# A change to a kernel

A Trainium2 kernel in raw Bass. Each change is traced through the code before it is run; then its result is given, and at the end why.

## The inputs

From the reference program:

~~~python
D_MODEL = 1024
BATCH = 1
SEQ = 2048
DEPTH = 1
D_MIX = D_MODEL
D_A = D_MIX // 4
D_B = D_MIX // 4
D_C = D_MIX // 2
A_HEADS = 4
A_HEAD_DIM = D_A // A_HEADS
SGU_CHUNK = 128
CONV_WIDTH = 31
C_HEADS = 4
C_HEAD_DIM = D_C // C_HEADS
HGRN_CHUNK = 64
LN_EPS = 1e-5
DEEPNORM_ALPHA = (2 * DEPTH) ** 0.25
DEEPNORM_BETA = (8 * DEPTH) ** -0.25
SPLIT_SIZES = (D_A, D_A, D_A, D_B, D_B, D_B, D_C, D_C, D_C, D_C)
D_IN = 3 * D_A + 3 * D_B + 4 * D_C
_first_inputs = first_inputs
_narrow_inputs = first_inputs
D_MIX_2 = D_MODEL
POOL_WINDOWS = (2, 4, 8, 16)
N_POOL_GROUPS = len(POOL_WINDOWS)
POOL_WIDTH = D_MIX_2 // 4
POOL_GROUP = POOL_WIDTH // N_POOL_GROUPS
DIFF_WIDTH = D_MIX_2 // 2
DIFF_HEAD_DIM = 64
DIFF_HEADS = DIFF_WIDTH // (2 * DIFF_HEAD_DIM)
SB_WIDTH = D_MIX_2 - POOL_WIDTH - DIFF_WIDTH
SB_HEAD_DIM = 64
SB_HEADS = SB_WIDTH // SB_HEAD_DIM
D_IN_2 = POOL_WIDTH + 3 * DIFF_WIDTH + 3 * SB_WIDTH
D_FF = -(-(8 * D_MODEL) // (3 * 256)) * 256
Q_BLOCK = 128
def setup_inputs(seed=0):
    out = dict(first_inputs(seed))
    for name, value in second_inputs(seed + 1).items():
        if name != "x":
            out[name + "_2"] = value
    return out
def setup_inputs(seed=0):
    import zlib
    import numpy as np
    out = dict(_drawn_inputs(seed))
    spreads = {}
    factors = {'lam_q2_2': 64.0, 'lam_k2_2': 64.0}
    for name, (base, spread) in spreads.items():
        noise = np.random.default_rng([zlib.crc32(name.encode()), seed]).standard_normal(out[name].shape)
        drawn = base * np.exp(spread * noise) if base else spread * noise
        out[name] = __import__('jax').numpy.asarray(drawn.astype(out[name].dtype))
    for name, factor in factors.items():
        out[name] = (out[name] * factor).astype(out[name].dtype)
    return out
~~~

## The kernel

This version passes the check below. Parts that the changes do not touch are left out, as marked.

~~~python
import math
from contextlib import ExitStack
import concourse.bass as bass
from concourse import mybir
F32 = mybir.dt.float32
F32R = mybir.dt.float32r
ALU = mybir.AluOpType
ACT = mybir.ActivationFunctionType
AX = mybir.AxisListType
P = 128
S = 2048
D = 1024
# ... lines 13 to 22 left out
    def wait(self, back=0):
# ... lines 24 to 44 left out
C_HEADS = 4
LEVELS = 7
# ... lines 47 to 70 left out
    before = [[] for _ in jobs]
# ... lines 72 to 136 left out
        self.bank = [c.enter_context(nc.psum_tensor(f"bank{n}", [P, TG], F32)) for n in range(BANKS)]
# ... lines 138 to 140 left out
def front(nc, sems, d, a, xT, w1, w2, x1, uT, qk_hi, qk_lo, vC, h1T, y1C):
# ... lines 142 to 144 left out
    HALF = [1 << n for n in range(LEVELS)]
# ... lines 146 to 170 left out
    with ExitStack() as c:
# ... lines 172 to 177 left out
        w_in, w_hi, w_lo, x_in, x_hi, x_lo, ident, bank = d.w_in, d.w_hi, d.w_lo, d.x_in, d.x_hi, d.x_lo, d.ident, d.bank
# ... lines 179 to 197 left out
        hg_q, hg_f, hg_v, hg_g = ([sb(f"hg_{m}{n}", [P, C_HEADS, P]) for n in range(2)] for m in "qfvg")
        hg_qd, hg_k, hg_scores, hg_vp, hg_kp, hg_state, hg_o = (
            sb(f"hg_{m}", [P, C_HEADS, P]) for m in ("qd", "k", "scores", "vp", "kp", "state", "o"))
        hg_decay = [sb(f"hg_decay{m}", [P, C_HEADS, P // (2 * m)]) for m in HALF]
        hg_mask = sb("hg_mask", [P, LEVELS, P])
        hg_ms = sb("hg_ms", [P, C_HEADS])
        lb_in, lb, one_less_lb, norm = (sb(n, [P, C_HEADS]) for n in ("lb_in", "lb", "one_less_lb", "norm"))
        minus_half, eps_in = sb("minus_half", [P, 4]), sb("eps_in", [P, 1])
        s_ps, t_ps, o_ps = (ps(f"hg_{n}_ps", [P, C_HEADS, P]) for n in "sto")
# ... lines 207 to 223 left out
        scores_ready, scores_read, v_turned, v_copied, k_turned, k_copied = (
            sem(f"hg_{n}") for n in ("scores_ready", "scores_read", "v_turned", "v_copied", "k_turned", "k_copied"))
        o_ready, kv_ready, state_ready, ms_ready, o_scaled, o_turned, y_ready, y_stored = (
            sem(f"hg_{n}") for n in ("o_ready", "kv_ready", "state_ready", "ms_ready", "o_scaled", "o_turned", "y_ready", "y_stored"))
# ... lines 228 to 269 left out
        def gpsimd(gp):
# ... lines 271 to 276 left out
            gp.memset(hg_mask[:, :, :], 1.0).then_inc(consts, 1)
            at = 3
            for n, m in enumerate(HALF):
                view = hg_mask[:, n, :].rearrange("p (j u) -> p j u", u=2 * m)
# ... lines 281 to 292 left out
            def hgrn_unit(n, step):
# ... lines 294 to 306 left out
                elif 2 <= step < 2 + LEVELS:
                    j, m = step - 2, HALF[step - 2]
                    gp.wait_ge(scores_ready, n * 8 + j + 2)
                    gp.wait_ge(k_ready, n * 8 + j + 1)
                    if j == 0:
                        whole = f[:, :, :].rearrange("p h (j a) -> p h j a", a=2)[:, :, :, 1]
                        kv = hg_k[:, :, :].rearrange("p h (j a) -> p h j a", a=2)[:, :, :, 0]
                        gp.tensor_tensor(kv, kv, whole, ALU.mult).then_inc(k_ready, 1)
                    else:
                        whole = hg_decay[j - 1][:, :, :].rearrange("p h (j a) -> p (h j) a", a=2)[:, :, 1]
                        kv = hg_k[:, :, :].rearrange("p h (j a u) -> p (h j) a u", a=2, u=m)[:, :, 0, :]
                        gp.tensor_tensor(kv, kv, whole.unsqueeze(2).to_broadcast([P, C_HEADS * P // (2 * m), m]), ALU.mult).then_inc(k_ready, 1)
# ... lines 319 to 337 left out
        def sync(sp):
# ... lines 339 to 375 left out
            def load_constants(step):
                if step == 0:
                    sp.dma_start(h[0][:, 0:A_HEADS * P].rearrange("p (h s) -> p h s", s=P), a["sgu_w"].rearrange("h t s -> t h s")).then_inc(sg_w_loaded, 16)
                    for head in range(A_HEADS):
                        at = slice(head % 2 * A_DIM, (head % 2 + 1) * A_DIM)
                        sp.dma_start(sg_bias[at, head // 2, :], a["sgu_b"][head, :].partition_broadcast(A_DIM)).then_inc(const_loads, 16)
# ... lines 382 to 386 left out
                                     allow_slow_non_contiguous=True).then_inc(const_loads, 16)
                elif step == 2:
                    for tile, v in ((cv_bias[:, :], "conv_b"), (cv_vec[:, 0, :], "conv_ln_g"), (cv_vec[:, 1, :], "conv_ln_b"),
                                    (lb_in[:, :], "hgrn_lb"), (norm[:, :], "hgrn_norm_g")):
                        sp.dma_start(tile, a[v].rearrange("(k p) -> p k", p=P), allow_slow_non_contiguous=True).then_inc(const_loads, 16)
                else:
                    for tile, v in ((ln_g, "post_ln_g"), (ln_b, "post_ln_b"), (n1_g, "norm1_g_2")):
                        sp.dma_start(tile[:, :], a[v].partition_broadcast(P)).then_inc(const_loads, 16)
            def begin(j):
                if j + 3 < J:
                    load_chunk(j + 3)
                if j < J and jobs[j][0] == "m1" and jobs[j][1] % 2 == 0:
                    load_residual(jobs[j][2])
            for k in range(2):
                load_x(0, k)
                load_chunk(k)
            for k in range(2, KB):
                load_x(0, k)
            load_chunk(2)
            y1_tiles, v_tiles = y1C.rearrange("t p k s -> p t k s"), vC.rearrange("t p b f -> p t b f")
            def unit(kind, *of):
                if kind == "leave":
                    leave(sp)
                elif kind == "begin":
                    begin(*of)
                elif kind == "const_load":
                    load_constants(*of)
                elif kind == "low":
                    j, = of
                    if 1 <= j <= J:
                        store(j - 1)
                    if j >= 2 and kinds[j - 2] == "v":
                        store_v(j - 2)
                elif kind == "x_load":
                    n, k = of
                    if x_free(x_loads[n]):
                        sp.wait_ge(job_done, x_free(x_loads[n]))
                    load_x(n, k)
                elif kind == "sg_load":
                    g, = of
                    all_stored(sp, P1B * g + 6)
                    if g:
                        sp.wait_ge(sg_stored, 32 * g)
                    t = slice(g * TG, (g + 1) * TG)
                    for tile, at in ((sg_u, 0), (sg_v, 2), (sg_gate, 4)):
                        sp.dma_start(tile, h1_rows[:, at:at + 2, t]).then_inc(sg_loaded, 16)
                elif kind == "sg" and of[1] == 3:
                    g = of[0]
                    sp.wait_ge(sg_y, g + 1)
                    for b in range(2):
                        sp.dma_start(y1_tiles[:, g * 4:g * 4 + 4, b, :], sg_v[:, b, :].rearrange("p (q s) -> p q s", s=P)).then_inc(sg_stored, 16)
                elif kind == "cv_load":
                    g, = of
                    all_stored(sp, P1B * g + 12)
                    if g:
                        sp.wait_ge(cv_stored, 32 * g)
                        sp.wait_ge(cv_done, g)
                    t = slice(g * TG, (g + 1) * TG)
                    sp.dma_start(cv_h[:, :, PAD:], h1_rows[:, 6:8, t]).then_inc(cv_loaded, 16)
                    sp.dma_start(cv_glu, h1_rows[:, 8:10, t]).then_inc(cv_loaded, 16)
                    sp.dma_start(cv_gate, h1_rows[:, 10:12, t]).then_inc(cv_loaded, 16)
                elif kind == "cv_norm" and of[1] == 2:
                    g = of[0]
                    sp.wait_ge(cv_y, g + 1)
                    for b in range(2):
                        sp.dma_start(y1_tiles[:, g * 4:g * 4 + 4, 2 + b, :], cv_glu[:, b, :].rearrange("p (q s) -> p q s", s=P)).then_inc(cv_stored, 16)
                elif kind == "hg_load":
                    n, = of
                    all_stored(sp, P1B * (n // 4 + 1))
                    if n >= 2:
                        sp.wait_ge(y_stored, 16 * (n - 1))
                    t = slice(n * P, (n + 1) * P)
                    for tile, at in ((hg_f, 16), (hg_v, 20), (hg_q, 12), (hg_g, 24)):
                        sp.dma_start(tile[n % 2][:, :, :], h1_rows[:, at:at + 4, t]).then_inc(hg_loaded[n % 2], 16)
                elif kind == "hg" and of[1] == 12:
                    n = of[0]
                    sp.wait_ge(y_ready, n + 1)
                    sp.dma_start(y1C[n][:, 4:8, :], hg_g[n % 2][:, :, :]).then_inc(y_stored, 16)
                elif kind == "ln" and of[1] == 2:
                    t = of[0]
# ... lines 467 to 472 stand in the diff
                if j >= BANKS:
                    bank_taken(pe, j - BANKS)
            def multiply(j, first, stop):
                x, slot, to = operand[j], j % SLOTS, bank[j % BANKS]
                for k in range(first, stop):
                    if j == first_of[x]:
                        if x in LN_OPERANDS:
                            pe.wait_ge(n1_lo, LN_OPERANDS[x] * 4 + 4)
                        else:
                            pe.wait_ge(x_lo_done, load_of[x] * KB + k + 1)
                    pe.matmul(to[:, :], w_hi[slot][:, k, :], x_hi[x % 2][:, k, :], start=k == 0, stop=False)
                    pe.matmul(to[:, :], w_hi[slot][:, k, :], x_lo[x % 2][:, k, :], start=False, stop=False)
                    m = pe.matmul(to[:, :], w_lo[slot][:, k, :], x_hi[x % 2][:, k, :], start=False, stop=k == KB - 1)
                    if k == KB - 1:
                        m.then_inc(job_done, 1)
            def gating_unit(g, step):
                if step == 0:
                    pe.wait_ge(sg_loaded, 48 * (g + 1))
                    if g:
                        pe.wait_ge(cv_scaled, g)
                    for q in range(4):
                        for b in range(2):
                            m = pe.transpose(c_ps[q // 2][:, q % 2 * 2 * P + b * P:q % 2 * 2 * P + (b + 1) * P], sg_v[:, b, q * P:(q + 1) * P], ident[:, :])
                    m.then_inc(sg_turned, 1)
                if step < 3:
                    return
                pe.wait_ge(sg_normed, g + 1)
                pe.wait_ge(sg_w_ready, 1)
                for b in range(2):
                    for q in range(4):
                        for half in range(2):
                            head = b * 2 + half
                            m = pe.matmul(c_ps[b][half * A_DIM:(half + 1) * A_DIM, q * P:(q + 1) * P],
                                          sg_vn[:, q, head * A_DIM:(head + 1) * A_DIM], sg_wT[:, head, :], start=True, stop=True)
                m.then_inc(sg_mixed, 1)
            def conv_norm(g, step):
                if step == 2:
                    return
                if step == 0:
                    pe.wait_ge(cv_done, g + 1)
                    pe.wait_ge(sg_y, g + 1)
                else:
                    pe.wait_ge(cv_sq, g + 1)
                for b in range(2):
                    m = pe.matmul(c_ps[step][:, :], cv_ones[:, :], (cv_sum if step == 0 else cv_glu)[:, b, :], start=b == 0, stop=b == 1)
                m.then_inc(cv_mean if step == 0 else cv_var, 1)
            def hgrn_unit(n, step):
                f, q_in, v = hg_f[n % 2], hg_q[n % 2], hg_v[n % 2]
                if step == 0:
                    pe.wait_ge(hg_loaded[n % 2], 64 * (n // 2 + 1))
                    if n:
                        pe.wait_ge(y_ready, n)
                    for head in range(C_HEADS):
                        m = pe.transpose(t_ps[:, head, :], v[:, head, :], ident[:, :])
                    m.then_inc(v_turned, 1)
                elif step < 2 + LEVELS:
                    j = step - 1
# ... lines 530 to 541 stand in the diff
                    pe.wait_ge(v_copied, n + 1)
                    for head in range(C_HEADS):
                        m = pe.transpose(t_ps[:, head, :], hg_k[:, head, :], ident[:, :])
                    m.then_inc(k_turned, 1)
                elif step == 10:
                    pe.wait_ge(scores_read, n * 8 + 8)
                    pe.wait_ge(q_ready, n * 8 + 8)
                    pe.wait_ge(k_copied, n + 1)
                    if n:
                        pe.wait_ge(state_ready, n)
                        pe.wait_ge(o_scaled, n)
                    for head in range(C_HEADS):
                        pe.matmul(o_ps[:, head, :], hg_scores[:, head, :], hg_vp[:, head, :], start=True, stop=False)
                        m = pe.matmul(o_ps[:, head, :], hg_qd[:, head, :], hg_state[:, head, :], start=False, stop=True)
                    m.then_inc(o_ready, 1)
                    for head in range(C_HEADS):
                        m = pe.matmul(t_ps[:, head, :], hg_kp[:, head, :], hg_vp[:, head, :], start=True, stop=True)
                    m.then_inc(kv_ready, 1)
                elif step == 12:
                    pe.wait_ge(o_scaled, n + 1)
                    pe.wait_ge(state_ready, n + 1)
                    for head in range(C_HEADS):
                        m = pe.transpose(t_ps[:, head, :], hg_o[:, head, :], ident[:, :])
                    m.then_inc(o_turned, 1)
            def norm_unit(t, step):
                if step == 3:
                    pe.wait_ge(h_ready, t + 1)
                    if t:
                        pe.wait_ge(n1_lo, t)
                    else:
                        pe.wait_ge(cv_scaled, NTG)
                    for k in range(KB):
                        m = pe.transpose(c_ps[k // 4][:, k % 4 * P:(k % 4 + 1) * P], h[t % 2][:, k * P:(k + 1) * P], ident[:, :])
                    m.then_inc(h_turned, 1)
            def turn_v(j):
                pe.wait_ge(act_out, act_count[j + 1])
                for t in range(4):
                    m = pe.transpose(bank[j % BANKS][:, t * P:(t + 1) * P], res[result_at[j] % RES][:, t * P:(t + 1) * P], ident[:, :])
                m.then_inc(v_turned_out, 1)
            def unit(kind, *of):
                if kind == "leave":
                    leave(pe)
                elif kind == "consts" and of[0] == 0:
                    pe.wait_ge(consts, 2)
                    pe.wait_ge(sg_w_loaded, 16)
                    for head in range(A_HEADS):
                        m = pe.transpose(s_ps[:, head, :], h[0][:, head * P:(head + 1) * P], ident[:, :])
                    m.then_inc(sg_w_turned, 1)
                elif kind == "begin" and of[0] < J:
                    begin(*of)
                elif kind == "bank":
                    bank_taken(pe, *of)
                elif kind == "mm":
                    multiply(*of)
                elif kind == "turn_v":
                    turn_v(*of)
                elif kind == "sg":
                    gating_unit(*of)
                elif kind == "cv_norm":
                    conv_norm(*of)
                elif kind == "hg":
                    hgrn_unit(*of)
                elif kind == "ln":
                    norm_unit(*of)
            return unit
        def scalar(act):
            def high_chunk(j):
                act.wait_ge(w_loaded[j % 2], 16 * (j // 2 + 1))
                if j >= SLOTS:
                    act.wait_ge(job_done, j - SLOTS + 1)
                act.activation(w_hi[j % SLOTS][:, :, :], w_in[j % 2][:, :, :], COPY).then_inc(w_hi_done, 1)
            def high_x(n):
                x = x_loads[n // KB]
                act.wait_ge(x_loaded[n % KB], 16 * (n // KB + 1))
                act.activation(x_hi[x % 2][:, n % KB, :], x_in[x % 2][:, n % KB, :], COPY).then_inc(x_hi_done, 1)
            def evacuate(j):
                stage_, _, b = jobs[j]
                n = result_at[j]
                act.wait_ge(job_done, j + 1)
                result_free(act, n)
# ... lines 622 to 639 left out
            def hgrn_unit(n, step):
                f, g = hg_f[n % 2], hg_g[n % 2]
                if step == 0:
# ... lines 643 to 645 left out
                    for head in range(C_HEADS):
                        m = act.activation(f[:, head, :], f[:, head, :], ACT.Identity, scale=one_less_lb[:, head:head + 1], bias=lb[:, head:head + 1])
# ... lines 648 to 651 left out
                    act.activation(hg_k[:, :, :], f[:, :, :], COPY, scale=-1.0, bias=1.0).then_inc(k_ready, 1)
                    for head in range(C_HEADS):
                        m = act.activation(g[:, head, :], g[:, head, :], COPY, scale=norm[:, head:head + 1])
# ... lines 655 to 663 left out
                elif step == 11:
                    act.wait_ge(kv_ready, n + 1)
                    if n:
                        act.wait_ge(o_scaled, n)
                    for head in range(C_HEADS):
                        m = act.activation(hg_kp[:, head, :], o_ps[:, head, :], ACT.Square, scale=P ** -0.5, accum_out=hg_ms[:, head:head + 1])
# ... lines 670 to 711 left out
        def vector(dve):
# ... lines 713 to 731 left out
                    dve.tensor_tensor(res[(n + 1) % RES][:, :].bitcast(F32R), bank[(j - 1) % BANKS][:, :], res[n % RES][:, :], ALU.subtract).then_inc(qk_out, 1)
                if j >= 2 and kinds[j - 2] == "v":
                    n = result_at[j - 2] + 1
                    dve.wait_ge(v_turned_out, v_count[j - 1])
                    result_free(dve, n)
                    dve.tensor_copy(res[n % RES][:, :], bank[(j - 2) % BANKS][:, :]).then_inc(v_out, 1)
            def gating_unit(g, step):
                vt = [c_ps[q // 2][:, q % 2 * 2 * P:(q % 2 + 1) * 2 * P] for q in range(4)]
                if step == 0:
                    dve.wait_ge(sg_turned, g + 1)
                    for q in range(4):
                        me.done(dve.bn_stats(sg_stats[:, q, :], vt[q]))
                    me.wait()
                    for q in range(4):
                        me.done(dve.bn_aggr(sg_mv[:, q, :], sg_stats[:, q, :]))
                    me.wait()
                    dve.tensor_copy(sg_rstd[:, :], sg_mv[:, :, 1]).then_inc(sg_var, 1)
                    return
                if step == 1:
                    dve.wait_ge(sg_rooted, g + 1)
                    for q in range(4):
                        me.done(dve.tensor_scalar(sg_vn[:, q, :], vt[q], sg_mv[:, q, 0:1], sg_rstd[:, q:q + 1], ALU.subtract, ALU.mult))
                    return
                if step == 2:
                    me.wait()
                    me.done(dve.tensor_tensor(sg_vn, sg_vn, sg_gain[:, :].unsqueeze(1).to_broadcast([P, 4, 2 * P]), ALU.mult))
                    me.wait()
                    dve.tensor_tensor(sg_vn, sg_vn, sg_shift[:, :].unsqueeze(1).to_broadcast([P, 4, 2 * P]), ALU.add).then_inc(sg_normed, 1)
                    return
                me.done(dve.tensor_tensor(sg_u, sg_u, sg_gate, ALU.mult))
                dve.wait_ge(sg_mixed, g + 1)
                for b in range(2):
                    me.done(dve.tensor_tensor(sg_v[:, b, :].rearrange("p (q t) -> p q t", t=P), c_ps[b][:, :].rearrange("p (q t) -> p q t", t=P),
                                              sg_bias[:, b, :].unsqueeze(1).to_broadcast([P, 4, P]), ALU.add))
                me.wait()
                dve.tensor_tensor(sg_v, sg_v, sg_u, ALU.mult).then_inc(sg_y, 1)
            def conv_taps(g, j):
                me.wait()
                for b in range(2):
                    seen = cv_h[:, b, j:j + TG]
                    if j == 0:
                        m = me.done(dve.tensor_scalar(cv_sum[:, b, :], seen, cv_taps[:, b, 0:1], cv_bias[:, b:b + 1], ALU.mult, ALU.add))
                    else:
                        m = me.done(dve.scalar_tensor_tensor(cv_sum[:, b, :], seen, cv_taps[:, b, j:j + 1], cv_sum[:, b, :], ALU.mult, ALU.add))
                if j == TAPS - 1:
                    me.wait()
                    dve.tensor_copy(cv_h[:, :, 0:PAD], cv_h[:, :, TG:TG + PAD]).then_inc(cv_done, 1)
            def conv_norm(g, step):
                if step == 0:
                    dve.wait_ge(cv_mean, g + 1)
                    dve.tensor_tensor(cv_sum, cv_sum, c_ps[0][:, :].unsqueeze(1).to_broadcast([P, 2, TG]), ALU.subtract).then_inc(cv_centred, 1)
                elif step == 1:
                    dve.wait_ge(cv_rooted, g + 1)
                    me.done(dve.reciprocal(cv_rstd, cv_rstd))
                    me.wait()
                    dve.tensor_tensor(cv_sum, cv_sum, cv_rstd.unsqueeze(1).to_broadcast([P, 2, TG]), ALU.mult).then_inc(cv_scaled, 1)
                else:
                    dve.wait_ge(cv_act, g + 1)
                    dve.tensor_tensor(cv_glu, cv_glu, cv_gate, ALU.mult).then_inc(cv_y, 1)
            def hgrn_unit(n, step):
                f, q_in, gate = hg_f[n % 2], hg_q[n % 2], hg_g[n % 2]
                if step == 0:
                    dve.wait_ge(f_ready, n + 1)
                    if n:
                        dve.wait_ge(o_ready, n)
                    dve.tensor_tensor(hg_qd[:, :, :], q_in[:, :, :], f[:, :, :], ALU.mult).then_inc(q_ready, 1)
                elif step == 1:
                    dve.wait_ge(scores_ready, n * 8 + 1)
                    dve.tensor_tensor(hg_scores[:, :, :], s_ps[:, :, :], ident[:, :].unsqueeze(1).to_broadcast([P, C_HEADS, P]), ALU.mult).then_inc(scores_read, 1)
                elif step < 2 + LEVELS:
                    j, m = step - 2, HALF[step - 2]
                    dve.wait_ge(scores_ready, n * 8 + j + 2)
                    dve.wait_ge(q_ready, n * 8 + j + 1)
                    if j == 0:
                        whole = f[:, :, :].rearrange("p h (j a) -> p h j a", a=2)[:, :, :, 0]
                        qv = hg_qd[:, :, :].rearrange("p h (j a) -> p h j a", a=2)[:, :, :, 1]
                        dve.tensor_tensor(qv, qv, whole, ALU.mult).then_inc(q_ready, 1)
                    else:
                        dve.wait_ge(decay_ready, n * LEVELS + j)
                        whole = hg_decay[j - 1][:, :, :].rearrange("p h (j a) -> p (h j) a", a=2)[:, :, 0]
# ... lines 812 to 819 stand in the diff
                    for head in range(C_HEADS):
                        m = dve.scalar_tensor_tensor(hg_state[:, head, :], hg_state[:, head, :], hg_decay[-1][:, head, 0:1], t_ps[:, head, :], ALU.mult, ALU.add)
                    m.then_inc(state_ready, 1)
                elif step == 11:
                    dve.wait_ge(hg_rooted, n + 1)
                    if n:
                        dve.wait_ge(o_turned, n)
                    dve.tensor_tensor(hg_o[:, :, :], o_ps[:, :, :], hg_ms[:, :].unsqueeze(2).to_broadcast([P, C_HEADS, P]), ALU.mult).then_inc(o_scaled, 1)
                elif step == 12:
                    dve.wait_ge(o_turned, n + 1)
                    dve.wait_ge(gate_ready, n + 1)
                    dve.tensor_tensor(gate[:, :, :], t_ps[:, :, :], gate[:, :, :], ALU.mult).then_inc(y_ready, 1)
            def norm_unit(t, step):
                b, zt = t % 2, z[:, t % 8, :]
                if step == 0:
                    dve.wait_ge(summed, t + 1)
                    dve.tensor_scalar(stat[:, b, 1:2], stat[:, b, 0:1], -1.0 / D, None, ALU.mult).then_inc(mean_ready, 1)
                elif step == 1:
                    dve.wait_ge(centred, t + 1)
                    dve.scalar_tensor_tensor(zt, zt, stat[:, b, 1:2], ln_g[:, :], ALU.add, ALU.mult).then_inc(gained, 1)
                    dve.wait_ge(gained, t + 1)
                    dve.wait_ge(rstd_ready, t + 1)
                    dve.scalar_tensor_tensor(zt, zt, stat[:, b, 2:3], ln_b[:, :], ALU.mult, ALU.add).then_inc(x1_ready, 1)
                elif step == 2:
                    dve.wait_ge(rstd2_ready, t + 1)
                    dve.scalar_tensor_tensor(h[b][:, :], zt, stat[:, b, 4:5], n1_g[:, :], ALU.mult, ALU.mult).then_inc(h_ready, 1)
                else:
                    x = ln_operand[t // 4]
                    dve.wait_ge(n1_hi, t + 1)
                    for half in range(2):
                        at = (slice(None), slice(half * 4, half * 4 + 4), slice(t % 4 * P, (t % 4 + 1) * P))
                        m = dve.tensor_tensor(x_lo[x % 2][at], c_ps[half][:, :].rearrange("p (k s) -> p k s", s=P), x_hi[x % 2][at].bitcast(F32), ALU.subtract)
                    m.then_inc(n1_lo, 1)
            for n in range(KB):
                low_x(n)
                if n < 2:
                    low_chunk(n)
            def constants():
                dve.wait_ge(sg_w_turned, 1)
                dve.tensor_copy(sg_wT[:, :, :], s_ps[:, :, :]).then_inc(sg_w_copied, 1)
                dve.wait_ge(const_loads, 16 * 16)
                me.done(dve.tensor_tensor(lb[:, :], lb_in[:, :], lb_in[:, :], ALU.subtract))
                me.wait()
                me.done(dve.tensor_scalar(lb[:, :], lb[:, :], 0.0, None, ALU.is_equal))
                me.wait()
                me.done(dve.reciprocal(one_less_lb[:, :], lb[:, :]))
                me.wait()
                me.done(dve.tensor_tensor(lb[:, :], lb[:, :], one_less_lb[:, :], ALU.mult))
                me.wait()
                me.done(dve.tensor_tensor(lb[:, :], lb[:, :], lb[:, :], ALU.subtract))
                me.wait()
                dve.tensor_scalar(one_less_lb[:, :], lb[:, :], -1.0, 1.0, ALU.mult, ALU.add).then_inc(lb_ready, 1)
                me.done(dve.tensor_scalar(ln_g[:, :], ln_g[:, :], D ** 0.5, None, ALU.mult))
                me.done(dve.tensor_scalar(n1_g[:, :], n1_g[:, :], D ** 0.5, None, ALU.mult))
                me.wait()
                dve.wait_ge(consts, 3 + 3 * LEVELS)
            def unit(kind, *of):
                if kind == "leave":
                    leave(dve)
                elif kind == "evict":
                    evict(*of)
                elif kind == "low":
                    if of[0] + 2 < J:
                        low_chunk(of[0] + 2)
                elif kind == "consts" and of[0] == 1:
                    constants()
                elif kind == "xf":
                    low_x(*of)
                elif kind == "sg":
                    gating_unit(*of)
                elif kind == "cv_gate":
                    g, = of
                    dve.wait_ge(cv_loaded, 48 * (g + 1))
                    me.done(dve.tensor_tensor(cv_h[:, :, PAD:], cv_h[:, :, PAD:], cv_glu, ALU.mult))
                elif kind == "cv_taps":
                    conv_taps(*of)
                elif kind == "cv_norm":
                    conv_norm(*of)
                elif kind == "hg":
                    hgrn_unit(*of)
# ... lines 900 to 920 left out
def attention_order(units, g):
# ... lines 922 to 927 left out
    for u in mine:
        g_, b, head, _ = units[u]
        if b < 5:
# ... lines 931 to 933 left out
            elif b >= 4 and units[u + 1][:3] != units[u][:3]:
                following[u] = {head: (g_, b + 1)}
# ... lines 936 to 1011 left out
    after = [[] for _ in steps]
# ... lines 1013 to 1079 left out
    before, slots = front_order(first)
# ... lines 1081 to 1124 left out
def back(nc, sems, d, a, order, p2_stored, wg, wu, wd, x1, uT, qk_hi, qk_lo, vC, m2C, x2, final_g, out):
# ... lines 1126 to 1173 left out
    with ExitStack() as c:
# ... lines 1175 to 1182 left out
        w_in, w_hi, w_lo, x_in, x_hi, x_lo, ident, bank = d.w_in, d.w_hi, d.w_lo, d.x_in, d.x_hi, d.x_lo, d.ident, d.bank
# ... lines 1184 to 1203 left out
        o_ps = ps("o_ps", [P, P])
# ... lines 1205 to 1217 left out
        o_read, o_squared, o_rooted, o_scaled, y_stored = (sem("o_read"), sem("o_squared"), sem("o_rooted"), sem("o_scaled"), pair("y_stored"))
# ... lines 1219 to 1393 left out
        def tensor(pe):
# ... lines 1395 to 1411 left out
            def scores(u, r, j):
                n, at, uses = seg_at[u, r, j]
                g, b, head, t = units[u]
                half = r if b < 4 else head
# ... lines 1416 to 1436 left out
            def product(u, j):
                (n, uses), = turn_at[("turn", u, j)]
                g, b, head, t = units[u]
# ... lines 1440 to 1443 left out
                for i in range(seg_width(u, j) // P):
                    s = j * 4 + i
                    value = v[:, s, :] if b < 4 else v[:, s, head * HD:(head + 1) * HD]
                    m = pe.matmul(o_ps[:, 0:P if b < 4 else HD], wT[product_at[u, j] % 2][:, i, :], value, start=s == 0, stop=s == t)
                m.then_inc(pv_done, 1)
            def result(u):
                (n, uses), = turn_at[("result", u, 2)]
                vw = P if kind_of(u) == "df" else HD
                pe.wait_ge(o_scaled, u + 1)
# ... lines 1453 to 1602 left out
        def vector(dve):
# ... lines 1604 to 1662 left out
            def weigh(u):
# ... lines 1664 to 1668 left out
                me.done(dve.tensor_tensor_scan(flip, flip, zero[:, 0:1].to_broadcast([P, w]), 1.0, ALU.mult, ALU.add))
# ... lines 1670 to 1679 left out
            def result(u, step):
# ... lines 1681 to 1683 left out
                if step == 1:
                    dve.wait_ge(o_rooted, u + 1)
                    dve.tensor_scalar(o[u % 2][:, 0:vw], o[u % 2][:, 0:vw], ss[:, u % 2, :], None, ALU.mult).then_inc(o_scaled, 1)
# ... lines 1687 to 1691 left out
                if vw == P:
                    dve.tensor_scalar(o[u % 2][:, :], o_ps[:, :], inverse[:, u % 2, 0:1], None, ALU.mult).then_inc(o_read, 1)
                else:
                    dve.tensor_copy(o[u % 2][:, 0:vw], o_ps[:, 0:vw]).then_inc(o_read, 1)
# ... lines 1696 to 1850 left out
~~~

## The check

Each version is built for the chip and then run in the instruction-level simulator with its race detector on. The run must end, and the outputs must be finite and agree with the reference within bounds. A version can fail by a data race, a semaphore race, a deadlock, NaN or inf, wrong values, a read of memory that it has not written, or a refusal by the build. The simulator fills memory that was never written with NaN and refuses most reads of bytes that still belong to an earlier tile. The race detector takes semaphore waits and drains, with what follows from them, as order. Queue order serves between TensorE's matmuls and transposes, except in the row-tile case below; on another engine it does not order a compute instruction's write after an earlier compute instruction's read, whatever the distance. It also counts as data races, when nothing orders them, two engines on one PSUM bank and 32-partition quadrant, reads included; two matmuls from different row tiles of one tiling mode into one bank and quadrant; and two Pool instructions in which different Q7 cores both read or both write the same 16 partitions, the cores being counted from each operand's start partition. A wait on an engine's compute instruction covers its earlier compute instructions. Most reads of SBUF or PSUM bytes last written under another tensor's name are refused, padding included.

## Change 1, to the kernel above

~~~diff
--- before.py
+++ after.py
@@ -467,6 +467,8 @@
                     sp.wait_ge(x1_ready, t + 1)
                     sp.dma_start(x1[t * P:(t + 1) * P, :], z[:, t % 8, :]).then_inc(x1_stored, 16)
             return unit
+        def late_ps(step):
+            return (o_ps if step % 2 else s_ps)[:, :, 0:P // 2].rearrange("p h (j u) -> p h j u", u=HALF[step - 1])
         def tensor(pe):
             def begin(j):
                 pe.wait_ge(w_lo_done, j + 1)
@@ -530,12 +532,20 @@
                     pe.wait_ge(k_ready, n * 8 + max(j, 1))
                     if j:
                         pe.wait_ge(q_ready, n * 8 + j)
-                    if n or j:
-                        pe.wait_ge(scores_read, n * 8 + j)
-                    else:
+                    if j == 1 and n:
+                        pe.wait_ge(o_scaled, n)
+                    elif j >= 2:
+                        pe.wait_ge(scores_read, n * 8 + j - 1)
+                    elif j == 0 and n:
+                        pe.wait_ge(scores_read, n * 8)
+                    elif j == 0:
                         pe.wait_ge(sg_w_copied, 1)
                     for head in range(C_HEADS):
-                        m = pe.matmul(s_ps[:, head, :], hg_k[:, head, :], (hg_qd if j else q_in)[:, head, :], start=True, stop=True)
+                        if j:
+                            late = hg_qd[:, head, :].rearrange("p (j a u) -> p j a u", a=2, u=HALF[j - 1])[:, :, 1, :]
+                            m = pe.matmul(late_ps(j)[:, head], hg_k[:, head, :], late, start=True, stop=True)
+                        else:
+                            m = pe.matmul(s_ps[:, head, :], hg_k[:, head, :], q_in[:, head, :], start=True, stop=True)
                     m.then_inc(scores_ready, 1)
                 elif step == 9:
                     pe.wait_ge(k_ready, n * 8 + 8)
@@ -812,8 +822,9 @@
                         qv = hg_qd[:, :, :].rearrange("p h (j a u) -> p (h j) a u", a=2, u=m)[:, :, 1, :]
                         dve.tensor_tensor(qv, qv, whole.unsqueeze(2).to_broadcast([P, C_HEADS * P // (2 * m), m]), ALU.mult).then_inc(q_ready, 1)
                     dve.wait_ge(scores_read, n * 8 + j + 1)
-                    dve.copy_predicated(hg_scores[:, :, :], hg_mask[:, j, :].bitcast(mybir.dt.int32).unsqueeze(1).to_broadcast([P, C_HEADS, P]),
-                                        s_ps[:, :, :]).then_inc(scores_read, 1)
+                    late = hg_scores[:, :, :].rearrange("p h (j a u) -> p h j a u", a=2, u=m)[:, :, :, 1, :]
+                    mask = hg_mask[:, j, :].bitcast(mybir.dt.int32).rearrange("p (j a u) -> p j a u", a=2, u=m)[:, :, 1, :]
+                    dve.copy_predicated(late, mask.unsqueeze(1).to_broadcast([P, C_HEADS, P // (2 * m), m]), late_ps(j + 1)).then_inc(scores_read, 1)
                 elif step == 10:
                     dve.wait_ge(kv_ready, n + 1)
                     dve.wait_ge(decay_ready, n * LEVELS + LEVELS)
~~~

### Trace

1. The hunks, in the diff's order.
- Hunk 1 adds `late_ps(step)`: columns 0:64 of each head of `o_ps` (odd step) or `s_ps` (even step), viewed as `p h j u` with `u=HALF[step - 1]`.
- Hunk 2, TensorE `hgrn_unit`, `j = step - 1` from 0 to 7: the wait on `scores_read` drops to `n*8+j-1` for j≥2. j=1 waits only `o_scaled ≥ n` (for n>0), and j=0 is unchanged. For j≥1 the matmul moves only the `a=1` halves of `hg_qd` (64 columns) into `late_ps(j)`.
- Hunk 3, VectorE level j from 0 to 6: `copy_predicated` writes the `a=1` halves of `hg_scores`, with the matching halves of `hg_mask`, from `late_ps(j + 1)`.

2. Shapes and indices. PE j uses `HALF[j-1]`. DVE level j uses `m = HALF[j]` and `late_ps(j+1)`, whose `u` is `HALF[j]`, so the two agree. For PE j=1, u=1: moving operand [128, 64, 1] with step 2, output [128, 64, 1], in `o_ps`. For j=4, u=8: [128, 8, 8], in `s_ps`. For j=7, u=64: [128, 1, 64], in `o_ps`. Each tensor is 4×128×4 = 2048 B per partition, one bank's size. Head h writes columns h·128 to h·128+63, and DVE reads exactly these, so no unwritten PSUM is read. The four heads share a bank with `start=True, stop=True`, and nothing accumulates onto them, so clearing the bits costs nothing. Step 10 reopens `o_ps` with `start=True` per head, each pair finished before the next head begins.

3. Counts per unit n. `scores_ready` reaches n·8+j+1 after PE j. `scores_read` reaches n·8+1 after DVE step 1 and n·8+j+2 after level j. `q_ready` reaches n·8+1 at step 0 and n·8+j+2 after level j's `qv` product. The increments are unchanged, eight per unit.

4. Is `s_ps` overwritten before it is read? PE j=2 waits `scores_read ≥ n*8+1`, which is DVE step 1, the reader of j=0's scores. PE j=4 waits n·8+3, the copy of level 1, which read j=2's output. PE j=6 waits n·8+5, the copy of level 3. The next unit's j=0 waits (n+1)·8, the copy of level 6, which covers level 5, the last reader of `s_ps`. Each write has its wait.

5. Is `o_ps` overwritten early at j=3, 5, 7? j=3 waits n·8+2, the copy of level 0, the reader of j=1's output. j=5 waits n·8+4 and j=7 waits n·8+6, the copy of level 4. Step 10 has `pe.wait_ge(scores_read, n * 8 + 8)`, the copy of level 6, before it writes `o_ps`. These close.

6. PE j=1 is a new writer of `o_ps` after unit n−1's readers. The DVE reader is step 11, `tensor_tensor(hg_o, o_ps, hg_ms...)`, which increments `o_scaled`, and `pe.wait_ge(o_scaled, n)` covers it. The ScalarE reader is the Square of step 11. DVE step 11 waits `hg_rooted ≥ n+1`, but the lines that raise `hg_rooted` are left out. The passing step 10 overwrites `o_ps` behind `o_scaled ≥ n` too. `hg_ms`, which DVE reads after `hg_rooted`, is the accumulator output of those Squares, so the data path runs from the Squares to that wait. For n=0, no printed line of `front` touches `o_ps` earlier.

7. Can `o_scaled ≥ n` at j=1 deadlock? PE step 0 of unit n already has `pe.wait_ge(y_ready, n)`. That is DVE step 12 of unit n−1, which waits `o_turned ≥ n`, raised by PE step 12 behind `o_scaled ≥ n`. The new wait is already met when it is reached. The other waits only became lower, so no cycle is added.

8. Bank conflicts between engines. PE j+1 can now overlap DVE's copy from j's output, and the two are in different tensors by parity: j=1 writes `o_ps` while DVE step 1 reads `s_ps`, and j=2 writes `s_ps` while level 0 reads `o_ps`. The allocation `ps` is left out. Each tensor is a full 2 KiB, as are the other printed PSUM tensors, which points to separate banks. ScalarE reads `o_ps` in unit n only after `kv_ready ≥ n+1`, behind PE step 10 and so behind level 6's copy. DVE's level-0 read in unit n+1 follows PE j=1, which follows `o_scaled`. No pair overlaps.

9. SBUF operands under the looser wait. PE j reads `hg_qd` after `q_ready ≥ n*8+j`, the product of level j−2, or step 0 for j=1. DVE level j−1 rewrites `hg_qd` only after `scores_ready ≥ n*8+j+1`, which is PE j done. GpSimd rewrites `hg_k` behind `gp.wait_ge(scores_ready, n * 8 + j + 2)`, and PE waits `k_ready`. Neither chain used `scores_read`. Writes to `hg_scores` stay chained by `dve.wait_ge(scores_read, n * 8 + j + 1)`.

10. Semaphore races. `scores_read`, `q_ready` and `o_scaled` are raised only by VectorE compute instructions in the printed lines. The Trainium skill, "PSUM — Partial Sum Buffer", states that the VectorE queue is strict FIFO and that an increment attached to an engine instruction fires on its completion. The check counts a wait on one instruction as covering that engine's earlier ones, so each value names one instruction.

11. Values. At a level with half m, query columns in the later half of each 2m block take keys from the earlier half: `qv` scales `a=1` and `kv` scales `a=0`. The lines that build `hg_mask` are left out, so its zeros in the `a=0` columns are not printed. The compact column j·m+u on the PE side matches `late[..., j, u]` on the DVE side. DVE step 1 still writes all of `hg_scores`, so the skipped columns are defined.

12. Operand legality. The moving operand and the output of the matmul have two free dimensions, SBUF in and fp32 PSUM out, with equal shapes. The `copy_predicated` has one PSUM input, and its SBUF operands start at partition 0. All three operands now have three free dimensions, [128, 4, 64/m, m], where the old ones had two. For m=2 the mask steps are 0 (count 4), 4 (count 32) and 1 (count 2), and the zero step prevents a merge. The Trainium skill, "SBUF — State Buffer", describes an operand as a 4-D layout of step and count pairs with the partition count held apart, which leaves room for three. The Trainium skill does not say what rank `copy_predicated` accepts. The old form proves only two free dimensions, so this remains a risk.

13. Weighing. No race, deadlock or unwritten read follows from the printed lines. The riskiest new access is PE j=1's write into `o_ps` over the previous unit's output, closed by `pe.wait_ge(o_scaled, n)`. The open points are the rank of the `copy_predicated` operands, which a build would meet first, and the unprinted mask. Neither is shown to fail. The version is expected to pass.

Verdict before the run: it passes the check (chance of passing: 69 in 100).

### Result

The version passed the check. It also gave the right result on a Trainium2 chip.

## Why change 1 passed

A near version failed with a data race:

~~~text
PsumBankConflict: PSUM bank conflict (core 0): PE WRITE(fr_hg_s_ps) and the earlier DVE READ(fr_hg_s_ps) both use PSUM bank 3, partitions 0-31, and nothing orders them: the earlier instruction is DVE instruction #147 and engine PE is only synchronized with DVE instructions through #146.
Prior Instruction I-33520 : DVE CopyPredicated wait:S[fr_hg_scores_read]>=1 out=[dt.float32@fr_hg_scores_set+1:[[512, 128], [2, 256]]] in=[dt.int32@fr_hg_mask_set+1:[[896, 128], [0, 4], [2, 64]], dt.float32@fr_hg_s_ps_set+64:[[512, 128], [128, 4], [1, 64]]]  update:S[fr_hg_scores_read]++1
[cut]
~~~

From that version to this one:

~~~diff
--- before.py
+++ after.py
@@ -469,5 +469,5 @@
             return unit
         def late_ps(step):
-            return s_ps[:, :, step % 2 * P // 2:(step % 2 + 1) * P // 2].rearrange("p h (j u) -> p h j u", u=HALF[step - 1])
+            return (o_ps if step % 2 else s_ps)[:, :, 0:P // 2].rearrange("p h (j u) -> p h j u", u=HALF[step - 1])
         def tensor(pe):
             def begin(j):
@@ -533,7 +533,11 @@
                     if j:
                         pe.wait_ge(q_ready, n * 8 + j)
-                    if n or j:
-                        pe.wait_ge(scores_read, n * 8 + (j if j < 2 else j - 1))
-                    else:
+                    if j == 1 and n:
+                        pe.wait_ge(o_scaled, n)
+                    elif j >= 2:
+                        pe.wait_ge(scores_read, n * 8 + j - 1)
+                    elif j == 0 and n:
+                        pe.wait_ge(scores_read, n * 8)
+                    elif j == 0:
                         pe.wait_ge(sg_w_copied, 1)
                     for head in range(C_HEADS):
~~~

The rule comes from the Trainium skill, "PSUM — Partial Sum Buffer", and the check counts it the same way: two engines on one bank and quadrant collide even at disjoint columns. The wait `pe.wait_ge(scores_read, n * 8 + j - 1)` lets TensorE write level j's scores while VectorE still copies those of j−1. This is safe only because `o_ps if step % 2 else s_ps` alternates two tensors of 4×128×4 = 2048 B per partition. The wait then names the VectorE instruction that read j−2's output, the last reader of the same tensor.

The near version alternated column halves of `s_ps` alone. Its message shows the copy of level 0, unit 0 (I-33520, waiting `scores_read` ≥ 1) reading `fr_hg_s_ps` at +64, in bank 3. The message is cut before the writer, but the waits leave only PE j=2, into columns 0:64: the copy follows j=1, and j=3 waits `scores_read` ≥ 2, which is that copy. It waits `scores_read` ≥ 1 and `q_ready` ≥ 2, the `qv` product just before that copy, which fits "through #146" against #147. For such a pair the skill reports `PSUM_COLLISION` and wrong reads; no chip run of the near version is shown.

Borrowing `o_ps` adds writers at odd j, the first at j=1. `pe.wait_ge(o_scaled, n)` orders that first write after the previous unit's VectorE read, an order that step 0's `pe.wait_ge(y_ready, n)` already implies.

The trace in hindsight. Step 8 decided it, with the counts of steps 4 to 6. Two statements are false. Step 1, "j=1 waits only `o_scaled ≥ n`": it also waits `k_ready` and `q_ready` at n·8+1. Step 8, "a full 2 KiB, as are the other printed PSUM tensors": `o_ps` in `back` is [P, P], 128 columns, 512 B in fp32. Neither touched the verdict. Step 6 (`hg_rooted`), step 8 (`ps`) and step 11 (`hg_mask`) rested on left-out lines. The run settles them: no conflict between `s_ps` and `o_ps` or with the Squares was reported, and the values agreed. The build accepted the `copy_predicated` operands doubted in step 12, and the chip gave the right result.

To carry over. When a TensorE wait is lowered by one so that a matmul overlaps VectorE's read of the previous result, check that the two outputs lie in different PSUM banks, not in different columns of one bank and quadrant. Check also that the first write into a borrowed tensor waits for that tensor's last readers.
